# A change to a kernel

A Trainium2 kernel in raw Bass. Each change is traced through the code before it is run; then its result is given, and at the end why.

## The inputs

From the reference program:

~~~python
D_MODEL = 1024
BATCH = 1
SEQ = 512
DEPTH = 2
CHUNK = 64
Q_BLOCK = 128
HEAD_DIM = 64
SB_HEADS = 8
SW_Q_HEADS = 8
SW_KV_HEADS = 2
SW_WINDOW = 128
SW_WINDOW_CHUNKS = SW_WINDOW // CHUNK
SB_W = SB_HEADS * HEAD_DIM
SW_Q_W = SW_Q_HEADS * HEAD_DIM
SW_KV_W = SW_KV_HEADS * HEAD_DIM
AB_IN = 3 * SB_W + SW_Q_W + 2 * SW_KV_W
AB_MIX = SB_W + SW_Q_W
HG_DK = 128
HG_HEADS = D_MODEL // HG_DK
HG_DV = D_MODEL // HG_HEADS
HG_KEY = HG_HEADS * HG_DK
HG_VAL = HG_HEADS * HG_DV
HG_IN = 2 * HG_KEY + 2 * HG_VAL
D_FF = 2816
CONV_W = 3
EPS = 1e-6
N_EVEN = (DEPTH + 1) // 2
N_ODD = DEPTH // 2
kernel_name = "chunk_causal_stickbreak_swa_hgrn2_hybrid"
_drawn_inputs = setup_inputs
def setup_inputs(seed: int = 0) -> dict:
    key = jax.random.key(seed)
    ks = jax.random.split(key, 24)
    f32 = jnp.float32
    def nrm(k, shape, scale):
        return jax.random.normal(k, shape, f32) * scale
    return {
        "x": nrm(ks[0], (BATCH, SEQ, D_MODEL), 1.0),
        "c": nrm(ks[1], (BATCH, D_MODEL), 1.0),
        "ada_w": nrm(ks[2], (DEPTH, D_MODEL, 6 * D_MODEL), 0.5 * D_MODEL ** -0.5),
        "ada_b": nrm(ks[3], (DEPTH, 6 * D_MODEL), 0.01),
        "norm_mix_g": 1.0 + nrm(ks[4], (DEPTH, D_MODEL), 0.02),
        "norm_ffn_g": 1.0 + nrm(ks[5], (DEPTH, D_MODEL), 0.02),
        "ab_w_in": nrm(ks[6], (N_EVEN, D_MODEL, AB_IN), D_MODEL ** -0.5),
        "ab_sinks": nrm(ks[7], (N_EVEN, SW_Q_HEADS), 0.5),
        "ab_w_out": nrm(ks[8], (N_EVEN, AB_MIX, D_MODEL), AB_MIX ** -0.5),
        "hg_w_in": nrm(ks[9], (N_ODD, D_MODEL, HG_IN), D_MODEL ** -0.5),
        "hg_lb_gamma": nrm(ks[10], (DEPTH, HG_KEY), 1.0),
        "hg_onorm_g": 1.0 + nrm(ks[11], (N_ODD, HG_DV), 0.02),
        "hg_w_out": nrm(ks[12], (N_ODD, HG_VAL, D_MODEL), HG_VAL ** -0.5),
        "ffn_w_gate": nrm(ks[13], (DEPTH, D_MODEL, D_FF), D_MODEL ** -0.5),
        "ffn_w_up": nrm(ks[14], (DEPTH, D_MODEL, D_FF), D_MODEL ** -0.5),
        "ffn_conv_w": nrm(ks[15], (DEPTH, CONV_W, D_FF), CONV_W ** -0.5),
        "ffn_conv_b": nrm(ks[16], (DEPTH, D_FF), 0.01),
        "ffn_w_down": nrm(ks[17], (DEPTH, D_FF, D_MODEL), D_FF ** -0.5),
        "final_g": 1.0 + nrm(ks[18], (D_MODEL,), 0.02),
    }
def setup_inputs(seed=0):
    import zlib
    import numpy as np
    out = dict(_drawn_inputs(seed))
    spreads = {}
    factors = {'ada_b': 3.217,
     'norm_mix_g': 6.092,
     'norm_ffn_g': 6.072,
     'ab_sinks': 8.0,
     'hg_onorm_g': 23.357,
     'ffn_conv_b': 8.0,
     'final_g': 8.262}
    for name, (base, spread) in spreads.items():
        noise = np.random.default_rng([zlib.crc32(name.encode()), seed]).standard_normal(out[name].shape)
        drawn = base * np.exp(spread * noise) if base else spread * noise
        out[name] = __import__('jax').numpy.asarray(drawn.astype(out[name].dtype))
    for name, factor in factors.items():
        out[name] = (out[name] * factor).astype(out[name].dtype)
    return out
~~~

## The kernel

This version passes the check below. Parts that the changes do not touch are left out, as marked.

~~~python
from contextlib import ExitStack
import concourse.bass as bass
import numpy as np
from concourse import mybir
F32 = mybir.dt.float32
F32R = mybir.dt.float32r
U32 = mybir.dt.uint32
ALU = mybir.AluOpType
ACT = mybir.ActivationFunctionType
AX = mybir.AxisListType
P = 128
SEQ = 512
D = 1024
DC = D // P
TB = SEQ // P
DEPTH = 2
# ... lines 17 to 24 left out
EPS = 1e-6
NEG = -1e30
BASE = 8
HALVES = (8, 16, 32, 64)
# ... lines 29 to 34 left out
MODS = 6
LAG = 2
KEEP_CLOCK = {1: 4, 2: 4, 3: 2}
LINE = 16
# ... lines 39 to 69 left out
MISC = (
# ... lines 71 to 78 left out
MISC_AT = {name: i for i, name in enumerate(MISC)}
# ... lines 80 to 89 left out
def constant_tables():
# ... lines 91 to 93 left out
    ones = np.ones((P, P))
# ... lines 95 to 97 left out
    for first in (-P, 0):
# ... lines 99 to 101 left out
    base = (s <= q) & (s // BASE == q // BASE)
    levels = np.zeros((P, LEVELS, 2 * P))
    n = np.arange(2 * P) % 64
    for j, half in enumerate(HALVES):
# ... lines 106 to 109 left out
def trunk(nc, x, c, ada_w, ada_b, norm_mix_g, norm_ffn_g, ab_w_in, ab_sinks, ab_w_out, hg_w_in,
          hg_lb_gamma, hg_onorm_g, hg_w_out, ffn_w_gate, ffn_w_up, ffn_conv_w, ffn_conv_b,
          ffn_w_down, final_g, tables, level_masks, out):
    with ExitStack() as ctx:
        def sem(name):
            return ctx.enter_context(nc.semaphore(name))
# ... lines 116 to 119 left out
        xT = sb("xT", [P, DC, SEQ])
        hT_hi = sb("hT_hi", [P, DC, SEQ], F32R)
        with ExitStack() as before:
            x_hat = sb("x_hat", [P, DC, SEQ], F32, before)
        hT_lo = sb("hT_lo", [P, DC, SEQ], F32R)
# ... lines 125 to 129 left out
        normed = sb("normed", [P, 2, SEQ + LINE])
        h32 = sb("h32", [P, 2, SEQ])
        square = sb("square", [P, 2, SEQ])
        sumsq = sb("sumsq", [P, SEQ])
        rstd = sb("rstd", [P, SEQ])
        table = sb("table", [P, 2 * P])
        ident, ones = table[:, 0:P], table[:, P:2 * P]
        small = sb("small", [P, 4, 96])
        mod = sb("mod", [P, DEPTH * MODS, DC])
        scale_g = sb("scale_g", [P, 4, DC])
# ... lines 140 to 145 left out
        with ExitStack() as s0:
# ... lines 147 to 168 left out
            with ExitStack() as first:
                quad_w = sb("quad_w", [P, 4, UNIT], F32R, first)
# ... lines 171 to 173 left out
        with ExitStack() as s1:
# ... lines 175 to 183 left out
            gate_o = sb("gate_o", [P, 2, SEQ], F32, s1)
            scores = sb("scores", [P, SEQ], F32, s1)
            states = sb("states", [P, 3, P], F32, s1)
            key_nat = sb("key_nat", [P, 3, P], F32, s1)
            masks = sb("masks", [P, P + LEVELS * 2 * P], F32, s1)
            oT1 = sb("oT1", [P, 2, SEQ], F32, s1)
            oT_hi = sb("oT_hi", [P, DC, SEQ], F32R, s1)
# ... lines 191 to 196 stand in the diff
        base_k, base_q = ada_raw[:, 2, 0:SEQ], ada_raw[:, 2, SEQ:2 * SEQ]
        tail_k = ada_raw[:, 0, 0:SEQ]
        q_dec = ada_raw[:, 1, :].rearrange("p (a n) -> p a n", a=2)
        gated_hi, gated_lo = [], []
        for layer in range(DEPTH):
            with ExitStack() as sf:
                gated_hi.append(sb(f"gated_hi{layer}", [P, FB, SEQ], F32R, sf))
# ... lines 204 to 207 left out
        zb = [bank(f"z{j}") for j in range(4)]
        obank = bank("obank")
        misc = bank("misc")
        x_banks = [zb[1 + dc % 3] for dc in range(DC)]
        unit_banks = [zb[0], zb[1], zb[2], zb[3], proj[0], proj[1], obank, zb[0]]
        quad_banks = [zb[0], proj[0], proj[1], obank]
        out_banks = [proj[0], proj[1], zb[2], zb[3]]
        down_banks = [[zb[0], zb[1], zb[2], zb[3]], [proj[0], proj[1], zb[0], zb[1]]]
        fin_banks = [[zb[2], zb[3], obank, misc], [proj[0], proj[1], zb[0], zb[1]]]
        pairs = [(proj[0], proj[1]), (zb[0], zb[1]), (zb[2], zb[3])]
# ... lines 218 to 252 left out
        misc_full = sem("misc_full")
        misc_free = sem("misc_free")
# ... lines 255 to 260 left out
        cond_ready = sem("cond_ready")
        ada_used = sem("ada_used")
        sum_dve = sem("sum_dve")
        mod_ready = sem("mod_ready")
        gap_full = sem("gap_full")
        gap_free = sem("gap_free")
        xt_full = sem("xt_full")
        x_new = sem("x_new")
# ... lines 269 to 274 stand in the diff
        tile_ready = sem("tile_ready")
        tile_dve = sem("tile_dve")
        v_ready = sem("v_ready")
        z_full = sem("z_full")
        abs_done = sem("abs_done")
        log_done = sem("log_done")
        sp_sum = sem("sp_sum")
        sp_hi = sem("sp_hi")
# ... lines 283 to 354 left out
        def level_views(j):
            half = HALVES[j]
# ... lines 357 to 441 left out
        def _(pool):
# ... lines 443 to 464 left out
            pool.wait_ge(x_new, 3 * DC)
# ... lines 466 to 470 left out
        def _(act):
# ... lines 472 to 476 left out
            def split(u, slot):
                if isinstance(u, int) and u < 4:
                    act.wait_ge(raw_in[slot], 32 * (u // 2 + 1))
                else:
                    act.wait_ge(raw_in[slot], u * 8 + (48 - 8 * slot))
                if isinstance(u, int) and u < 4:
                    dst = (w_hi[:, slot, :], quad_hi[slot])[u // 2]
                else:
                    dst = w_hi[:, slot, :]
                    if isinstance(u, int) and u < 6:
                        act.wait_ge(quad_half, 1)
                    else:
                        act.wait_ge(unit_mm, u - 1)
                nc.scalar.activation(dst, w_raw[:, slot, :], ACT.Copy).then_inc(hi_done, 1)
# ... lines 491 to 497 left out
            def squares(n, dc):
                act.wait_ge(x_new, 8 * n + dc + 1)
                if dc > 2:
                    act.wait_ge(ss_done, 5 * (n - 1) + dc - 2)
                dst = square[:, dc % 2, :] if dc else sumsq[:]
                nc.scalar.activation(dst, xT[:, dc, :], ACT.Square).then_inc(sq_done, 1)
            def root(n):
                act.wait_ge(misc_full, MISC_AT[f"norm{n}"] + 1)
# ... lines 506 to 514 stand in the diff
            def head_hi(src, dc):
                nc.scalar.activation(hT_hi[:, dc, :], src[:, dc, :], ACT.Copy).then_inc(h_hi, 1)
            def rows(dst, lo, n, src):
                act.dma_start(small_nat[lo:lo + n, dst, :], src).then_inc(cols_in, 16)
            def x_squares(i):
                act.wait_ge(x_in[i], 16)
                nc.scalar.activation(x_unit[i], x_nat[:, i, :], ACT.Square, accum_out=sumsq[:, i:i + 1]
                                     ).then_inc(x_square, 1)
# ... lines 523 to 532 left out
            nc.scalar.activation(cond[:, 0, :], c_col, ACT.Exp, scale=-1.0).then_inc(cond_exp, 1)
            for i in range(TB - 1):
                x_squares(i)
            act.wait_ge(misc_full, MISC_AT["small"] + 1)
            nc.scalar.activation(small[:].rearrange("p a n -> p (a n)"), misc[:, 0:4 * 96], ACT.Copy
                                 ).then_inc(misc_free, 1)
            x_squares(TB - 1)
            act.wait_ge(x_square, TB)
            nc.scalar.activation(sumsq[:, 8:8 + TB], sumsq[:, 0:TB], ACT.Ln, bias=EPS, scale=1.0 / D
                                 ).then_inc(x_log, 1)
            act.wait_ge(x_log, 1)
            nc.scalar.activation(sumsq[:, 16:16 + TB], sumsq[:, 8:8 + TB], ACT.Exp, scale=-0.5).then_inc(x_root, 1)
            act.wait_ge(x_root, 1)
            for i in range(TB):
                nc.scalar.activation(x_unit[i], x_nat[:, i, :], ACT.Copy, scale=sumsq[:, 16 + i:17 + i]
# ... lines 548 to 553 left out
            def first_norm(h):
                act.wait_ge(first_mods, h + 1)
                for dc in range(HALVES0 * h, HALVES0 * (h + 1)):
                    nc.scalar.activation(hT_hi[:, dc, :], x_hat[:, dc, :], ACT.Identity,
                                         scale=scale_g[:, 0, dc:dc + 1], bias=mod[:, 0, dc:dc + 1]
                                         ).then_inc(h_hi, 1)
                    if dc + 1 < HALVES0 * (h + 1):
                        if dc >= 1:
                            act.wait_ge(h_lo, dc)
                        nc.scalar.activation(normed[:, (dc + 1) % 2, 2:2 + SEQ], x_hat[:, dc + 1, :], ACT.Identity,
                                             scale=scale_g[:, 0, dc + 1:dc + 2], bias=mod[:, 0, dc + 1:dc + 2]
                                             ).then_inc(normed_done, 1)
            def x_rows(dcs):
                for dc in dcs:
                    act.wait_ge(xt_full, dc + 1)
                    nc.scalar.activation(xT[:, dc, :], x_banks[dc][:], ACT.Copy).then_inc(x_new, 1)
# ... lines 570 to 577 left out
            nc.scalar.activation(lower[:, 1, :], lower[:, 0, :], ACT.Exp).then_inc(lower_exp, 1)
            def window_exp(h):
# ... lines 580 to 585 left out
                for b in range(TB):
                    z, lo, at, n = window_block(b, s)
                    nc.scalar.activation(p_bufs[s][:, at:at + n], z[:, lo:lo + n], ACT.Exp,
                                         bias=soft[:, s, 0, b:b + 1], accum_out=soft[:, s, 1, b:b + 1])
# ... lines 590 to 598 left out
            for kind, b in STEPS0:
# ... lines 600 to 612 left out
                elif kind == "u":
                    split(u + 2, u % 2)
                    if b < WQ:
                        act.wait_ge(unit_mm, u + 1)
                        if SV <= b:
                            if b - SV == 2:
                                act.wait_ge(misc_full, MISC_AT["V4"] + 1)
                            if b - SV == 3:
                                act.wait_ge(misc_full, MISC_AT["V1"] + 1)
# ... lines 622 to 632 left out
                elif kind == "A":
# ... lines 634 to 640 left out
                    link(nc.scalar.activation(soft_a[:], soft_a[:], ACT.Exp, scale=-1.0))
                    nc.scalar.activation(soft_a[:], soft_a[:], ACT.Ln, bias=1.0).then_inc(log_done, 1)
                    if b:
                        act.wait_ge(cum_full, 4 * b)
                    for i, j in enumerate(LATER_FIRST):
                        at = slice(Z_OFF[j], Z_OFF[j] + Z_LEN[j])
                        act.wait_ge(sp_sum, 4 * b + i + 1)
                        nc.scalar.activation(softplus[:, 0, at], soft_a[:, at], ACT.Copy).then_inc(sp_hi, 1)
                elif kind == "B":
                    if b:
                        act.wait_ge(pv_done, b)
                    for i, j in enumerate(LATER_FIRST):
                        act.wait_ge(cum_full, 4 * b + i + 1)
                        nc.scalar.activation(weights[:, Z_OFF[j]:Z_OFF[j] + Z_LEN[j]], zb[j][:, 0:Z_LEN[j]],
                                             ACT.Exp).then_inc(wt_done, 1)
                elif kind == "L":
                    window_exp(b)
                elif kind == "T":
                    act.wait_ge(misc_full, MISC_AT[f"V{b}"] + 1)
                    nc.scalar.activation(v_nat0[:, :, b * P:(b + 1) * P],
                                         misc[:].rearrange("p (t n) -> p t n", t=TB), ACT.Copy
                                         ).then_inc(misc_free, 1)
# ... lines 663 to 667 left out
                head_hi(oT0, h - 1)
                if h + 2 < SW_HEADS:
                    window_exp(h + 2)
            act.wait_ge(o_free, DC)
            head_hi(oT0, DC - 1)
            def out_units(u0, n):
                for o in range(DC):
# ... lines 675 to 685 stand in the diff
                def one(f):
                    u = u0 + 2 * f
                    behind_pair = isinstance(f, int)
                    if behind_pair:
                        split_first(u + 2)
                    else:
                        split(u + 2, 0)
                    act.wait_ge(unit_mm, u + 1)
                    nc.scalar.activation(normed[:, 0, 2:2 + SEQ], proj[0][:], ACT.Copy
# ... lines 695 to 697 left out
                    act.wait_ge(conv_done, base + f + 1)
                    nc.scalar.activation(square[:, 1, :], square[:, 0, :], ACT.Gelu_apprx_tanh,
                                         bias=conv_col(layer, 3, f)).then_inc(gelu_done, 1)
                    split(u + 3, 1)
                    act.wait_ge(gp_done, base + f + 2)
# ... lines 703 to 707 left out
            def down(u0, n, last=False):
# ... lines 709 to 712 left out
                for q in range(4):
                    squares(n, q)
# ... lines 715 to 719 left out
                if last:
                    act.wait_ge(misc_full, MISC_AT["fin"] + 1)
                    nc.scalar.activation(out_nat[:, TB - 1, 0:512], misc[:], ACT.Copy).then_inc(misc_free, 1)
# ... lines 723 to 736 left out
            def head_root(o):
                act.wait_ge(misc_full, MISC_AT[f"osq{o}"] + 1)
                if o:
                    act.wait_ge(ho_done, o)
                nc.scalar.activation(square[:, 1, :], misc[:], ACT.Ln, bias=EPS, scale=1.0 / P
                                     ).then_inc(misc_free, 1)
                act.wait_ge(misc_free, MISC_AT[f"osq{o}"] + 1)
                nc.scalar.activation(square[:, 1, :], square[:, 1, :], ACT.Exp, scale=-0.5
                                     ).then_inc(orstd_done, 1)
            def gated_head_hi(o):
                act.wait_ge(ho_done, o + 1)
                nc.scalar.activation(oT_hi[:, o, :], oT1[:, o % 2, :], ACT.Copy).then_inc(h_hi, 1)
            f_tile, g_tile = normed[:, 0, 2:2 + SEQ], normed[:, 1, 2:2 + SEQ]
            for h in range(HG_HEADS + 1):
# ... lines 751 to 770 left out
                if h:
                    act.wait_ge(misc_full, MISC_AT[f"key{p}"] + 1)
                    nc.scalar.activation(key_nat[:], misc[:, 0:384].rearrange("p (t n) -> p t n", t=3),
                                         ACT.Copy).then_inc(misc_free, 1)
                if h < HG_HEADS:
                    act.wait_ge(f_ready, h + 1)
                    nc.scalar.activation(f_tile, k_hg[:], ACT.Ln, bias=1.0, scale=-1.0).then_inc(logf_done, 1)
                    act.wait_ge(cum_done, h + 1)
                    nc.scalar.activation(decay[:], cum[:], ACT.Exp).then_inc(dec_done, 1)
# ... lines 780 to 782 left out
                    nc.scalar.activation(level_e[:, E_Q, :], level_e[:, E_Q, :], ACT.Exp).then_inc(level_exp, 1)
# ... lines 784 to 791 left out
                if h:
                    act.wait_ge(ho_full, p + 1)
                    nc.scalar.activation(square[:, 0, :], obank[:], ACT.Square).then_inc(osq_done, 1)
                if h < HG_HEADS:
                    act.wait_ge(diff_done, 2 * h + 2)
                    e = level_e[:, E_LEVEL:, :]
                    nc.scalar.activation(e, e, ACT.Exp).then_inc(level_exp, 1)
# ... lines 799 to 809 left out
            nc.scalar.activation(fin_rstd[:, 0:TB], misc[:, 0:TB], ACT.Ln, bias=EPS, scale=1.0 / D).then_inc(fin_log, 1)
            act.wait_ge(fin_log, 1)
            nc.scalar.activation(fin_rstd[:, 0:TB], fin_rstd[:, 0:TB], ACT.Exp, scale=-0.5).then_inc(rstd_done, 1)
            act.wait_ge(rstd_done, 4)
            for i in range(TB):
# ... lines 815 to 817 left out
                nc.scalar.activation(out_nat[:, i, 0:512], src, ACT.Copy, scale=fin_rstd[:, i:i + 1]
# ... lines 819 to 823 left out
        def _(dve):
# ... lines 825 to 829 left out
            def split(u, slot):
                dve.wait_ge(hi_done, u + 1)
                nc.vector.tensor_tensor(w_lo[:, slot, :], w_raw[:, slot, :], w_hi[:, slot, :].bitcast(F32),
                                        ALU.subtract).then_inc(lo_done, 1)
            def quad_split(u):
                dve.wait_ge(hi_done, u + 1)
                hi, lo = (w_hi[:, u, :], w_lo[:, u, :]) if u < 2 else (quad_hi[u % 2], quad_lo[u % 2])
                nc.vector.tensor_tensor(lo, w_raw[:, u % 2, :], hi.bitcast(F32), ALU.subtract).then_inc(quad_low, 1)
            def split_first(u):
                dve.wait_ge(half_hi, BEHIND_PAIR[u])
                nc.vector.tensor_tensor(w_lo[:, 0, 0:HALF_UNIT], w_raw[:, 0, 0:HALF_UNIT],
                                        w_hi[:, 0, 0:HALF_UNIT].bitcast(F32), ALU.subtract).then_inc(half_lo, 1)
            def split_second(u):
                dve.wait_ge(hi_done, u + 1)
                nc.vector.tensor_tensor(w_lo[:, 0, HALF_UNIT:], w_raw[:, 0, HALF_UNIT:],
                                        w_hi[:, 0, HALF_UNIT:].bitcast(F32), ALU.subtract).then_inc(lo_done, 1)
            def add_squares(n, dc):
                if 0 < dc < DC - 2:
                    dve.wait_ge(sq_done, 8 * (n - 1) + dc + 1)
                    if 5 * (n - 1) + dc - 1:
                        dve.wait_ge(ss_done, 5 * (n - 1) + dc - 1)
                    nc.vector.tensor_tensor(sumsq[:], sumsq[:], square[:, dc % 2, :], ALU.add).then_inc(ss_done, 1)
# ... lines 852 to 867 stand in the diff
                                                       scalar=shift[:, d:d + 1], in1=hT_hi[:, d, :].bitcast(F32),
                                                       op0=ALU.add, op1=ALU.subtract).then_inc(h_lo, 1)
            def low(base, dc, src):
                dve.wait_ge(h_hi, base + dc + 1)
                nc.vector.tensor_tensor(hT_lo[:, dc, :], src, hT_hi[:, dc, :].bitcast(F32), ALU.subtract
                                        ).then_inc(h_lo, 1)
            def mod_group(g):
                bias = bias_col[:, g * DC:(g + 1) * DC]
                dve.wait_ge(misc_full, MISC_AT[f"mod{g}"] + 1)
                nc.vector.tensor_tensor(mod[:, g, :], misc[:, 0:DC], bias, ALU.add).then_inc(misc_free, 1)
                dve.wait_ge(misc_free, MISC_AT[f"mod{g}"] + 1)
                if g % 3 == 1:
                    nc.vector.scalar_tensor_tensor(out=scale_g[:, g // 3, :], in0=mod[:, g, :], scalar=1.0,
                                                   in1=norm_g[g // 3], op0=ALU.add, op1=ALU.mult
                                                   ).then_inc(mod_ready, 1)
            def gap_mod(g, bank):
                at = GAP_MODS.index(g) + 1
                dve.wait_ge(gap_full, at)
                nc.vector.tensor_tensor(mod[:, g, :], bank[:, 0:DC], bias_col[:, g * DC:(g + 1) * DC], ALU.add
                                        ).then_inc(gap_free, 1)
                dve.wait_ge(gap_free, at)
                if g % 3 == 1:
                    nc.vector.scalar_tensor_tensor(out=scale_g[:, g // 3, :], in0=mod[:, g, :], scalar=1.0,
                                                   in1=norm_g[g // 3], op0=ALU.add, op1=ALU.mult
                                                   ).then_inc(mod_ready, 1)
            dve.wait_ge(table_in, 16)
            nc.vector.tensor_copy(ident_r[:], ident).then_inc(gp_done, 1)
            for h in range(SW_HEADS):
                nc.vector.tensor_scalar(slope_r[:, h, :], ident, 2.0 ** (-8.0 * (h + 1) / SW_HEADS), None,
                                        ALU.mult).then_inc(tables_ready, 1)
            nc.vector.memset(normed[:, 0, 0:2], 0.0).then_inc(small_ready, 1)
            dve.wait_ge(cond_exp, 1)
            link(nc.vector.tensor_scalar(cond[:, 1, :], cond[:, 0, :], 1.0, None, ALU.add))
            link(nc.vector.reciprocal(cond[:, 0, :], cond[:, 1, :]))
            nc.vector.tensor_tensor(cond[:, 2, :], c_col, cond[:, 0, :], ALU.mult).then_inc(cond_ready, 1)
            dve.wait_ge(cond_ready, 1)
            def first_block(h, i):
                k, acc = i, ada_sum[:, h, :]
                dve.wait_ge(ada_first_in[h][k], 16)
                raw, scale = ada_first[:, DC * (1 - h) + k, :], cond[:, 2, k:k + 1]
                if i == 0:
                    nc.vector.tensor_scalar(acc, raw, scale, None, ALU.mult).then_inc(first_used, 1)
                else:
                    dve.wait_ge(first_used, DC * h + i)
                    nc.vector.scalar_tensor_tensor(out=acc, in0=raw, scalar=scale, in1=acc, op0=ALU.mult,
                                                   op1=ALU.add).then_inc(first_used, 1)
            def first_columns(h):
                dcs = slice(HALVES0 * h, HALVES0 * (h + 1))
                dve.wait_ge(misc_full, MISC_AT[f"first{h}"] + 1)
                nc.vector.tensor_tensor(mod[:, 0:2, dcs], misc[:, 0:DC].rearrange("p (g k) -> p g k", g=2),
                                        bias_col[:, 0:2 * DC].rearrange("p (g k) -> p g k", g=2)[:, :, dcs], ALU.add
                                        ).then_inc(misc_free, 1)
                dve.wait_ge(misc_free, MISC_AT[f"first{h}"] + 1)
# ... lines 921 to 923 left out
            def first_low(dc):
                h = dc // HALVES0
                if dc % HALVES0 == 0:
                    if dc:
                        dve.wait_ge(h_lo, dc - 1)
                    dve.wait_ge(unit_new, dc + 1)
                    dve.wait_ge(first_mods, h + 1)
                    nc.vector.tensor_scalar(normed[:, 0, 2:2 + SEQ], x_hat[:, dc, :], scale_g[:, 0, dc:dc + 1],
                                            mod[:, 0, dc:dc + 1], ALU.mult, ALU.add).then_inc(first_normed, 1)
                    dve.wait_ge(first_normed, h + 1)
                else:
                    dve.wait_ge(normed_done, dc - h)
                dve.wait_ge(h_hi, dc + 1)
                nc.vector.tensor_tensor(hT_lo[:, dc, :], normed[:, dc % 2, 2:2 + SEQ], hT_hi[:, dc, :].bitcast(F32),
                                        ALU.subtract).then_inc(h_lo, 1)
            def ada_block(g, k):
# ... lines 940 to 943 left out
                acc, scale = ada_sum[:, g % 4, :], cond[:, 2, k:k + 1]
                if k == 0:
                    if g >= 6:
                        if g - 4 in GAP_MODS:
                            dve.wait_ge(gap_full, GAP_MODS.index(g - 4) + 1)
                        else:
                            dve.wait_ge(misc_full, MISC_AT[f"mod{g - 4}"] + 1)
                    nc.vector.tensor_scalar(acc, raw, scale, None, ALU.mult).then_inc(ada_used, 1)
                else:
                    dve.wait_ge(ada_used, m)
                    nc.vector.scalar_tensor_tensor(out=acc, in0=raw, scalar=scale, in1=acc, op0=ALU.mult,
                                                   op1=ALU.add).then_inc(ada_used, 1)
# ... lines 956 to 962 left out
            dve.wait_ge(misc_free, MISC_AT["small"] + 1)
            nc.vector.tensor_tensor(lower[:, 0, :], gamma[0], gamma[1], ALU.subtract).then_inc(small_ready, 1)
# ... lines 965 to 1005 left out
            def window_norm(h):
# ... lines 1007 to 1010 left out
                for b in range(TB):
                    _, _, at, n = window_block(b, s)
                    nc.vector.tensor_scalar(p_bufs[s][:, at:at + n], p_bufs[s][:, at:at + n],
                                            soft[:, s, 2, b:b + 1], None, ALU.mult).then_inc(p_norm, 1)
# ... lines 1015 to 1023 left out
            for kind, b in STEPS0:
# ... lines 1025 to 1034 left out
                elif kind == "u":
                    if b != WQ + 3:
                        split(u + 2, u % 2)
                    if b >= WQ:
                        dve.wait_ge(unit_mm, u + 1)
                        src = proj[u % 2]
                        if b == WV:
                            dve.wait_ge(misc_full, MISC_AT["V0"] + 1)
                            nc.vector.tensor_copy(vT0[:, 0, :], src[:]).then_inc(proj_free[u % 2], 1)
                        else:
# ... lines 1045 to 1048 left out
                            nc.vector.tensor_scalar(q_odd[hp][HEAD:P, :], src[HEAD:P, :], HEAD ** -0.5, None,
                                                    ALU.mult).then_inc(proj_free[u % 2], 1)
# ... lines 1051 to 1070 left out
                elif kind == "B" and b == 0:
                    clear_queries()
                elif kind == "L":
# ... lines 1074 to 1076 left out
                elif kind == "C" and b % 2:
# ... lines 1078 to 1094 left out
            window_out(SW_HEADS - 1)
            low(h_base["o0"], DC - 1, oT0[:, DC - 1, :])
            def out_units(u0, n, gate):
                for o in range(DC):
                    if o == 0:
                        split_first(u0 + 2)
                        split_second(u0 + 2)
# ... lines 1102 to 1110 stand in the diff
                    if n == 3 and o < DC - 2:
                        ada_blocks(2 if o in (3, 4) else 1)
                    if n == 1 and o == 2:
                        mod_group(3)
                    if n == 1 and o == DC - 1:
                        gap_mod(4, obank)
                    if n == 3 and o == 2:
                        gap_mod(10, zb[1])
# ... lines 1119 to 1122 left out
            def ffn(layer, u0, base, first_block, blocks):
                lc = chain[0]
                def one(f, with_block=False):
# ... lines 1126 to 1132 left out
                    nc.vector.tensor_scalar(square[:, 0, :], normed[:, 0, 0:SEQ], conv_col(layer, 0, f), None,
                                            ALU.mult).then_inc(dve_chain, 1)
                    dve.wait_ge(dve_chain, lc + 2 * f + 1)
                    nc.vector.scalar_tensor_tensor(out=square[:, 0, :], in0=normed[:, 0, 1:1 + SEQ],
                                                   scalar=conv_col(layer, 1, f), in1=square[:, 0, :],
                                                   op0=ALU.mult, op1=ALU.add).then_inc(dve_chain, 1)
                    dve.wait_ge(dve_chain, lc + 2 * f + 2)
                    nc.vector.scalar_tensor_tensor(out=square[:, 0, :], in0=normed[:, 0, 2:2 + SEQ],
                                                   scalar=conv_col(layer, 2, f), in1=square[:, 0, :],
                                                   op0=ALU.mult, op1=ALU.add).then_inc(conv_done, 1)
# ... lines 1143 to 1145 left out
                    dve.wait_ge(gelu_done, base + f + 1)
# ... lines 1147 to 1149 left out
                    dve.wait_ge(gp_hi, base + f + 1)
# ... lines 1151 to 1160 left out
            def down(u0, n, gate, last=False):
                def final_scale(dc):
                    dve.wait_ge(x_new, 8 * n + dc + 1)
                    nc.vector.tensor_scalar(fin_x[dc], xT[:, dc, :], fin_g[:, dc:dc + 1], None, ALU.mult
                                            ).then_inc(fin_y, 1)
                def half_out(half, u):
                    for q in range(4):
                        dc = 4 * half + q
                        if q < 3:
                            dve.wait_ge(down_full, 3 * (n - 2 + half) + q + 1)
                        else:
                            dve.wait_ge(unit_mm, u)
                        nc.vector.scalar_tensor_tensor(out=xT[:, dc, :], in0=down_banks[half][q][:],
                                                       scalar=mod[:, gate, dc:dc + 1], in1=xT[:, dc, :],
                                                       op0=ALU.mult, op1=ALU.add).then_inc(x_new, 1)
# ... lines 1176 to 1236 left out
            for h in range(HG_HEADS + 1):
# ... lines 1238 to 1283 left out
                if h:
                    dve.wait_ge(lev_full, p + 1)
                    for j in range(LEVELS):
                        half = HALVES[j]
# ... lines 1288 to 1341 left out
            dve.wait_ge(rstd_done, 4)
            for i in range(TB):
                dve.wait_ge(fin_full, 2 + i)
                nc.vector.tensor_scalar(out_nat[:, i, 512:D], fin_banks[1][i][:], fin_rstd[:, i:i + 1], None,
                                        ALU.mult).then_inc(fin_dve, 1)
        @block.tensor
        def _(pe):
            def mm(dst, weights_ap, moving, start=False, stop=False):
                return nc.tensor.matmul(dst, weights_ap, moving, start=start, stop=stop,
                                        skip_group_check=True)
            def misc_wait(name):
                if MISC_AT[name]:
                    pe.wait_ge(misc_free, MISC_AT[name])
# ... lines 1355 to 1362 left out
            def out_part(u, slot, ks, dst):
                for k in ks:
                    if k in (ks[0], DC // 2):
                        parts_ready(u, k if u in BEHIND_PAIR else 0)
                    pe.wait_ge(h_lo, h_base["o1"] + k + 1)
# ... lines 1368 to 1373 left out
                    elif u in PAIRS and k == DC // 2 - 1:
                        last.then_inc(pair_half, 1)
            def unit(u, slot, dst, h_from=None, mod_group=None):
                for k in range(DC):
                    parts_ready(u, k)
                    if h_from is not None:
                        pe.wait_ge(h_lo, h_from + k + 1)
                    at = slice(k * P, (k + 1) * P)
                    mm(dst, w_hi[:, slot, at], hT_hi[:, k, :], start=(k == 0))
                    mm(dst, w_hi[:, slot, at], hT_lo[:, k, :])
                    last = mm(dst, w_lo[:, slot, at], hT_hi[:, k, :], stop=(k == DC - 1))
# ... lines 1385 to 1388 left out
            def unit_pair(u, h_from, ks=range(DC)):
                parts_ready(u + 1)
                steps = [(k, 0) for k in ks] + [(k, 1) for k in ks]
                for k, s in sorted(steps, key=lambda step: step[0] + LAG * step[1]):
                    if s == 0:
                        pe.wait_ge(h_lo, h_from + k + 1)
                    at = slice(k * P, (k + 1) * P)
                    mm(proj[s][:], w_hi[:, s, at], hT_hi[:, k, :], start=(k == 0))
                    mm(proj[s][:], w_hi[:, s, at], hT_lo[:, k, :])
                    last = mm(proj[s][:], w_lo[:, s, at], hT_hi[:, k, :], stop=(k == DC - 1))
                    if k == DC - 1:
                        last.then_inc(unit_mm, 1)
                    elif s == 0 and k == DC // 2 - 1:
                        last.then_inc(pair_half, 1)
            def norm_sum(n):
# ... lines 1404 to 1413 stand in the diff
                    mm(zb[3][:], ones, sumsq[:], True, True)
            def gap_columns(g, bank):
                pe.wait_ge(ada_used, DC * (g - 1))
                for dc in range(DC):
                    last = mm(bank[:, dc:dc + 1], ada_sum[:, g % 4, dc * P:(dc + 1) * P], ones[:, 0:1], True, True)
                last.then_inc(gap_full, 1)
            def mod_columns(g, k):
                bank, full = (obank, gap_full) if g in GAP_MODS else (misc, misc_full)
                if k == MOD_FROM:
                    pe.wait_ge(ada_used, DC * (g - 1))
                    if g not in GAP_MODS:
                        misc_wait(f"mod{g}")
                for dc in MOD_COLUMNS[k]:
                    last = mm(bank[:, dc:dc + 1], ada_sum[:, g % 4, dc * P:(dc + 1) * P], ones[:, 0:1],
# ... lines 1428 to 1430 left out
            def small_transposes():
                for i in range(4):
                    last = nc.tensor.transpose(misc[:, 96 * i:96 * (i + 1)], small_nat[0:96, i, :], ident[0:96, 0:96])
                last.then_inc(misc_full, 1)
            def x_transpose(i, dc):
                return nc.tensor.transpose(x_banks[dc][:, i * P:(i + 1) * P], x_nat[:, i, dc * P:(dc + 1) * P], ident)
            def first_sums(h):
                for g in range(2):
                    for dc in range(HALVES0):
                        col, at = HALVES0 * g + dc, slice(g * 512 + dc * P, g * 512 + (dc + 1) * P)
                        last = mm(misc[:, col:col + 1], ada_sum[:, h, at], ones[:, 0:1],
                                  start=True, stop=True)
                last.then_inc(misc_full, 1)
            def quad(h):
# ... lines 1445 to 1449 left out
                pe.wait_ge(h_hi, dc + 1)
# ... lines 1451 to 1454 left out
                pe.wait_ge(h_lo, dc + 1)
# ... lines 1456 to 1461 left out
                for k in range(1, HALVES0):
                    dc = HALVES0 * h + k
                    pe.wait_ge(h_lo, dc + 1)
# ... lines 1465 to 1472 left out
            def x_columns(dcs):
                for dc in dcs:
                    if dc >= 3:
                        pe.wait_ge(x_new, dc - 2)
# ... lines 1477 to 1520 left out
            def window_logits(h):
# ... lines 1522 to 1529 left out
                for b in range(TB):
                    z, lo, _, n = window_block(b, s)
                    if b % 2 == 0:
                        first = P if b == 0 else 0
# ... lines 1534 to 1839 left out
~~~

## The check

Each version is built for the chip and then run in the instruction-level simulator with its race detector on. The run must end, and the outputs must be finite and agree with the reference within bounds. A version can fail by a data race, a semaphore race, a deadlock, NaN or inf, wrong values, a read of memory that it has not written, or a refusal by the build. The simulator fills memory that was never written with NaN and refuses most reads of bytes that still belong to an earlier tile.

## Change 1, to the kernel above

~~~diff
--- before.py
+++ after.py
@@ -191,6 +191,7 @@
             oT_lo = sb("oT_lo", [P, DC, SEQ], F32R, s1)
             last_dec = sb("last_dec", [P, 2, TB], F32, s1)
         starts = rstd
+        token_halves = [slice(0, SEQ // 2), slice(SEQ // 2, SEQ)]
         fin_rstd = rstd
         k_odd = [h32[:, 0, :], h32[:, 1, :], square[:, 0, :], square[:, 1, :]]
         q_odd = [normed[:, 0, LINE:LINE + SEQ], normed[:, 1, LINE:LINE + SEQ], sumsq[:], rstd[:]]
@@ -269,6 +270,13 @@
         sq_done = sem("sq_done")
         ss_done = sem("ss_done")
         rstd_done = sem("rstd_done")
+        x_first = sem("x_first")
+        sq_first = sem("sq_first")
+        sum_first = sem("sum_first")
+        log_first = sem("log_first")
+        rstd_first = sem("rstd_first")
+        normed_first = sem("normed_first")
+        hi_first = sem("hi_first")
         normed_done = sem("normed_done")
         h_hi = sem("h_hi")
         h_lo = sem("h_lo")
@@ -506,9 +514,39 @@
                 nc.scalar.activation(rstd[:], misc[:], ACT.Ln, bias=EPS, scale=1.0 / D).then_inc(misc_free, 1)
                 act.wait_ge(misc_free, MISC_AT[f"norm{n}"] + 1)
                 nc.scalar.activation(rstd[:], rstd[:], ACT.Exp, scale=-0.5).then_inc(rstd_done, 1)
+            def last_square(n):
+                act.wait_ge(ss_done, 5 * n)
+                act.wait_ge(x_first, n // 2 + 1)
+                nc.scalar.activation(square[:, 1, token_halves[0]], xT[:, DC - 1, token_halves[0]], ACT.Square
+                                     ).then_inc(sq_first, 1)
+                act.wait_ge(x_new, 8 * n + DC)
+                nc.scalar.activation(square[:, 1, token_halves[1]], xT[:, DC - 1, token_halves[1]], ACT.Square
+                                     ).then_inc(sq_done, 1)
+            def root_halves(n):
+                for i, half in enumerate(token_halves):
+                    if i == 0:
+                        act.wait_ge(sum_first, n // 2 + 1)
+                    else:
+                        act.wait_ge(misc_full, MISC_AT[f"norm{n}"] + 1)
+                    first = nc.scalar.activation(rstd[:, half], misc[:, half], ACT.Ln, bias=EPS, scale=1.0 / D)
+                    if i == 0:
+                        first.then_inc(log_first, 1)
+                        act.wait_ge(log_first, n // 2 + 1)
+                        nc.scalar.activation(rstd[:, half], rstd[:, half], ACT.Exp, scale=-0.5).then_inc(rstd_first, 1)
+                    else:
+                        first.then_inc(misc_free, 1)
+                        act.wait_ge(misc_free, MISC_AT[f"norm{n}"] + 1)
+                        nc.scalar.activation(rstd[:, half], rstd[:, half], ACT.Exp, scale=-0.5).then_inc(rstd_done, 1)
             def modulated(n):
                 shift = mod[:, 6 * (n // 2) + 3 * (n % 2), :]
-                for dc in range(DC):
+                if n % 2:
+                    act.wait_ge(normed_first, n // 2 + 1)
+                    nc.scalar.activation(hT_hi[:, 0, 0:SEQ // 2], normed[:, 0, 2:2 + SEQ // 2], ACT.Identity,
+                                         bias=shift[:, 0:1]).then_inc(hi_first, 1)
+                    act.wait_ge(normed_done, 8 * n - 1)
+                    nc.scalar.activation(hT_hi[:, 0, SEQ // 2:SEQ], normed[:, 0, 2 + SEQ // 2:2 + SEQ], ACT.Identity,
+                                         bias=shift[:, 0:1]).then_inc(h_hi, 1)
+                for dc in range(n % 2, DC):
                     act.wait_ge(normed_done, 8 * n + dc - 1)
                     nc.scalar.activation(hT_hi[:, dc, :], normed[:, dc % 2, 2:2 + SEQ], ACT.Identity,
                                          bias=shift[:, dc:dc + 1]).then_inc(h_hi, 1)
@@ -675,11 +713,12 @@
                     if o == 0:
                         split_first(u0 + 2)
                         split_second(u0 + 2)
-                    elif o < DC - 1:
+                    else:
                         split(u0 + o + 2, o % 2)
-                    squares(n, o)
-                split(u0 + DC + 1, 1)
-                root(n)
+                    if o < DC - 1:
+                        squares(n, o)
+                last_square(n)
+                root_halves(n)
                 modulated(n)
             def ffn(layer, u0, base):
                 act.preload_act_table_set(GELU_SET)
@@ -852,16 +891,39 @@
             def normalise(n):
                 base = h_base[f"norm{n}"]
                 shift = mod[:, 6 * (n // 2) + 3 * (n % 2), :]
+                dve.wait_ge(mod_ready, n)
+                if n % 2:
+                    for i, half in enumerate(token_halves):
+                        to = slice(2 + half.start, 2 + half.stop)
+                        if i == 0:
+                            dve.wait_ge(rstd_first, n // 2 + 1)
+                        else:
+                            dve.wait_ge(rstd_done, n)
+                        nc.vector.scalar_tensor_tensor(out=normed[:, 0, to], in0=xT[:, 0, half],
+                                                       scalar=scale_g[:, n, 0:1], in1=rstd[:, half],
+                                                       op0=ALU.mult, op1=ALU.mult
+                                                       ).then_inc(normed_done if i else normed_first, 1)
+                    for i, half in enumerate(token_halves):
+                        to = slice(2 + half.start, 2 + half.stop)
+                        if i == 0:
+                            dve.wait_ge(normed_first, n // 2 + 1)
+                            dve.wait_ge(hi_first, n // 2 + 1)
+                        else:
+                            dve.wait_ge(normed_done, 8 * n - 1)
+                            dve.wait_ge(h_hi, base + 1)
+                        low_half = nc.vector.scalar_tensor_tensor(
+                            out=hT_lo[:, 0, half], in0=normed[:, 0, to], scalar=shift[:, 0:1],
+                            in1=hT_hi[:, 0, half].bitcast(F32), op0=ALU.add, op1=ALU.subtract)
+                    low_half.then_inc(h_lo, 1)
                 dve.wait_ge(rstd_done, n)
-                dve.wait_ge(mod_ready, n)
-                for dc in range(DC + 1):
+                for dc in range(n % 2, DC + 1):
                     if dc < DC:
                         if dc >= 2:
                             dve.wait_ge(h_lo, base + dc - 1)
                         nc.vector.scalar_tensor_tensor(out=normed[:, dc % 2, 2:2 + SEQ], in0=xT[:, dc, :],
                                                        scalar=scale_g[:, n, dc:dc + 1], in1=rstd[:],
                                                        op0=ALU.mult, op1=ALU.mult).then_inc(normed_done, 1)
-                    if dc:
+                    if dc > n % 2:
                         d = dc - 1
                         dve.wait_ge(h_hi, base + d + 1)
                         nc.vector.scalar_tensor_tensor(out=hT_lo[:, d, :], in0=normed[:, d % 2, 2:2 + SEQ],
@@ -1102,9 +1164,11 @@
                     elif o < DC - 1:
                         split(u0 + o + 2, o % 2)
                     dve.wait_ge(unit_mm, u0 + o + 1)
-                    nc.vector.scalar_tensor_tensor(out=xT[:, o, :], in0=out_banks[o % 4][:],
-                                                   scalar=mod[:, gate, o:o + 1], in1=xT[:, o, :],
-                                                   op0=ALU.mult, op1=ALU.add).then_inc(x_new, 1)
+                    for half in token_halves if o == DC - 1 else [slice(0, SEQ)]:
+                        last = nc.vector.scalar_tensor_tensor(out=xT[:, o, half], in0=out_banks[o % 4][:, half],
+                                                              scalar=mod[:, gate, o:o + 1], in1=xT[:, o, half],
+                                                              op0=ALU.mult, op1=ALU.add)
+                        last.then_inc(x_new if half.stop == SEQ else x_first, 1)
                     add_squares(n, o)
                     if n == 1 and o < DC - 2:
                         ada_blocks(1)
@@ -1404,10 +1468,14 @@
                 pe.wait_ge(ss_done, 5 * n)
                 misc_wait(f"norm{n}")
                 mm(misc[:], ones, sumsq[:], start=True)
-                for s in range(2):
-                    pe.wait_ge(sq_done, 8 * (n - 1) + 7 + s)
-                    last = mm(misc[:], ones, square[:, s, :], stop=(s == 1))
-                last.then_inc(misc_full, 1)
+                pe.wait_ge(sq_done, 8 * (n - 1) + 7)
+                mm(misc[:], ones, square[:, 0, :])
+                if n % 2:
+                    pe.wait_ge(sq_first, n // 2 + 1)
+                    mm(misc[:, token_halves[0]], ones, square[:, 1, token_halves[0]], stop=True).then_inc(sum_first, 1)
+                pe.wait_ge(sq_done, 8 * n)
+                rest = token_halves[1] if n % 2 else slice(0, SEQ)
+                mm(misc[:, rest], ones, square[:, 1, rest], stop=True).then_inc(misc_full, 1)
                 if n == 3:
                     gap_columns(11, obank)
                 for _ in range(KEEP_CLOCK.get(n, 0)):
~~~

### Trace

1. The diff, in order.
- `token_halves` is added: columns 0:256 and 256:512.
- Seven semaphores are added: x_first, sq_first, sum_first, log_first, rstd_first, normed_first, hi_first.
- ACT gains `last_square` (square slot 1, xT chunk 7) and `root_halves` (bank misc, rstd). `modulated` splits chunk 0 of hT_hi for odd n.
- ACT `out_units` moves the last split before the last square.
- DVE `normalise` splits chunk 0 of normed and hT_lo for odd n, and moves the mod_ready wait.
- DVE `out_units` splits the last xT update, with increments on x_first and x_new.
- PE `norm_sum` splits the last accumulation into misc by columns for odd n.

2. Counts for x. At o = 7 DVE writes xT[:, 7, 0:256] and increments x_first, then writes 256:512 and increments x_new, since `half.stop == SEQ`. For n = 1 x_first is 1, and for n = 3 it is 2; ACT waits for `n // 2 + 1`, also 1 and 2. For o = 0..6 the single slice ends at SEQ, so x_new still gains 8 per n and reaches `8 * n + DC`. ACT squares the first half while DVE writes the second. The bytes are disjoint, and this is SBUF.

3. Could square slot 1 be overwritten early? Its previous content is dc = 5, read by the fifth DVE add. `act.wait_ge(ss_done, 5 * n)` requires that add. sq_done gains 7 from squares 0..6 and one from the second half, so `8 * (n - 1) + 7` covers dc = 6 and `8 * n` covers the last half. sq_first is 1 and then 2. These match.

4. Order of the ACT split. The o = 7 branch runs `split(u0 + 9, 1)`, whose wait is unit_mm at u0 + 8. Before the change the same split followed the o = 7 square. That PE unit needs earlier splits and does not need the norm. DVE's last xT update waits for the same count, so PE finishes that unit without the norm and no cycle forms here.

5. PE accumulation. `mm(misc[:], ones, sumsq[:], start=True)` sets the bits of all 512 columns, square slot 0 adds to all of them, and then columns 0:256 and 256:512 each receive one further add. The split has no second start flag, so it clears nothing. For even n `rest` is the full width. The sums are right.

6. rstd. The first Ln writes columns 0:256 and increments log_first to 1 or 2, which is waited on before the Exp in place. The second Ln increments misc_free, as the old root did. Both reads of misc come before that increment on ACT, whose queue is strict FIFO, so the next user of misc is held behind both. rstd_done gains one per norm. Older readers of rstd lie behind the DVE and PE events that sum_first already follows.

7. DVE and ACT on chunk 0 for n = 1. `first_norm` gives normed_done 3 + 3 = 6. The second half makes it 7, equal to `8 * n - 1`. The dc = 1 write makes it 8, which `modulated` at dc = 1 awaits. hi_first covers hT_hi[:, 0, 0:256]; h_hi at base + 1 covers the rest. DVE's low halves wait for both, and h_lo rises once. At dc = 2, slot 0 is rewritten after h_lo base + 1. At dc = 8 only d = 7 is treated. h_hi and h_lo each gain 8. For n = 3 the second half takes normed_done to 23 when the earlier norms add eight each, and `8 * 3 - 1` is 23.

8. Deadlock between the chunk 0 halves? DVE writes the first half after rstd_first and the second after rstd_done. ACT emits both in `root_halves`, before `modulated`. ACT then waits for normed_first and normed_done, which DVE raises before waiting for hi_first. No cycle forms. Old hT_hi readers, for n = 1 the output projection matmuls, finished before DVE passed its last unit_mm wait, which precedes x_first.

9. The bank of misc. PE issues `mm(misc[:, token_halves[0]], ...).then_inc(sum_first, 1)`, waits only for `sq_done, 8 * n`, and then writes misc[:, 256:512]. ACT, after the square that raises sq_done to 8n, waits for `sum_first` and runs Ln reading misc[:, 0:256]. Is the second matmul ordered against that first Ln? PE waits for no event later than the square, and log_first is awaited only by ACT. ACT waits for misc_full only after the first Ln and its Exp. So neither direction is ordered.

10. The bytes are disjoint, but is the bank? 512 fp32 columns are one 2 KiB bank, and both accesses cover all 128 partitions, so all four quadrants. The Trainium skill's page "PSUM — Partial Sum Buffer" states that a TensorE write and a ScalarE read in one bank and quadrant at the same time collide, even at disjoint columns, and that the chip does not arbitrate.

11. Times for n = 1. The same event, sq_done = 8, releases the PE write, and the ACT read follows that square directly on ACT's own queue. The first-half matmul can finish during the second square, since it needs only sq_first. Then sum_first is already 1 when ACT arrives, and both engines enter misc together. The old code had ACT wait for misc_full, raised by the last matmul, so no write remained. n = 3 repeats the pattern with counts 24 and 2.

12. Does another line separate them? `misc_wait` ran before the first matmul and cannot hold the third. KEEP_CLOCK matmuls use zb[3] and come later. No printed line closes the pair.

13. Weighing. Counts, SBUF hazards and accumulation flags hold. The one open access pair is PE's write of misc[:, 256:512] against ACT's read of misc[:, 0:256], unordered and likely to coincide at the first odd norm. The forecast is a PSUM bank conflict; the remaining doubt is whether the checker treats disjoint columns of one bank as a conflict.

Verdict before the run: it fails with a data race (chance of passing: 25 in 100).

### Result

The version failed with a data race.

~~~text
PsumBankConflict: PSUM bank conflict (core 0): Activation READ(misc) and the earlier PE WRITE(misc) both use PSUM bank 7, partitions 0-31, and nothing orders them: the earlier instruction is PE instruction #1205 and engine Activation is only synchronized with PE instructions through #1204.
Prior Instruction I-5693 :  PE Matmult wait:S[sq_done]>=8 out=[dt.float32@misc_set+256:[[512, 128], [1, 256]]] in=[dt.float32@square_set+768:[[1024, 128], [1, 256]], dt.float32@table_set+128:[[256, 128], [1, 128]]] start_tensor_calc=False stop_tensor_calc=True tile_size=(128, 128) tile_position=(0, 0)  update:S[misc_full]++1
Current Instruction I-1172 : ACT Activation wait:S[sum_first]>=1 out=[dt.float32@rstd_set:[[512, 128], [1, 256]]] in=[dt.float32@misc_set:[[512, 128], [1, 256]], 0.000001, 0.0009765625, 0] func=ActivationFunctionType.Ln  update:S[log_first]++1
~~~

## Trying a fix

Step 9 found this pair: PE #1205, the matmul into `misc[:, rest]` behind `sq_done` >= 8, and the Ln behind `sum_first` >= 1 share PSUM bank 7. PE must wait for `log_first`; that keeps the halves and lets the first Exp overlap the last matmul.

~~~diff
--- before.py
+++ after.py
@@ -1475,4 +1475,6 @@
                     mm(misc[:, token_halves[0]], ones, square[:, 1, token_halves[0]], stop=True).then_inc(sum_first, 1)
                 pe.wait_ge(sq_done, 8 * n)
+                if n % 2:
+                    pe.wait_ge(log_first, n // 2 + 1)
                 rest = token_halves[1] if n % 2 else slice(0, SEQ)
                 mm(misc[:, rest], ones, square[:, 1, rest], stop=True).then_inc(misc_full, 1)
~~~

The first Ln raises `log_first` to 1 and then 2, so the last matmul follows its read of misc; the second Ln already follows `misc_full`. No cycle forms, because that Ln needs only `sum_first`, raised earlier by PE, and ACT's own squares. The second increment of `log_first` follows PE's first wait through `sum_first`. The remaining risk is a fault in the split of chunk 0 or in left-out lines that this message hid; the printed counts argue against it. Chance of passing: 88 in 100.

The patched version passed the check.

The run confirms that `pe.wait_ge(log_first, n // 2 + 1)` closes the conflict in the simulator and that no second fault was hidden behind it; the patched version was not run on a chip. This is a cure: it orders the last matmul after the read of the same bank. It gives up the overlap of that matmul with the first Ln. Accumulating columns 256:512 in another bank, from the first matmul on, would avoid that wait, if a bank is free at that point; the printed lines do not settle that.

## Why change 1 failed

The Trainium skill's PSUM page gives the rule: a TensorE write and a ScalarE read in one bank and quadrant at the same time collide even at disjoint columns, with error 1004 and mostly wrong data for the reader. Before the change, ACT's wait for `misc_full`, raised by the norm's last matmul, kept its read behind every write. A chip run whose accesses overlap would be harmed; not run.

The trace in hindsight. Step 9 decided it: `neither direction is ordered`, with step 10 naming one bank and four quadrants. Both hold.

Step 12 miscounts: for odd n the full-width sumsq and slot 0 matmuls and the first-half matmul come before the second-half one, so the write in question is the fourth, not `the third`; its conclusion about `misc_wait` stands. Step 7's figure for n = 3 rests on `when the earlier norms add eight each`, which the printed `normalise` loop supports. Step 4's earlier splits, step 6's older readers of rstd and step 8's older hT_hi readers rest partly on lines left out. Step 11's coincidence in time is an estimate, and the message shows only missing order.

The first result settles the doubt in step 13: the checker treats disjoint columns of one bank as a conflict. The patched version passes with the split of chunk 0 untouched, which agrees with steps 7 and 8.

To carry over. When a PSUM sum is split by columns so that another engine can read one part early, check that each matmul write into the whole bank and quadrant, not just into the columns read, is ordered before that read or after it.
